# A change to a kernel

A Trainium2 kernel in Tile. Each change is traced through the code before it is run; then its result is given, and at the end why.

## The inputs

From the reference program:

~~~python
D_MODEL = 1024
BATCH = 1
SEQ = 512
DEPTH = 4
DEC_BATCH = 1
DEC_SEQ = 32
PAST_LEN = 256
CHUNK = 64
Q_BLOCK = 128
N_MIXERS = 3
N_A_LAYERS = (DEPTH + 2) // 3
N_B_LAYERS = (DEPTH + 1) // 3
N_C_LAYERS = DEPTH // 3
ROPE_THETA = 500000.0
EPS = 1e-6
D_SUB = 64
H_A = D_MODEL // (2 * D_SUB)
ROT_A = D_SUB // 4
H_B = 4
DQK_B = D_MODEL // (2 * H_B)
DV_B = D_MODEL // H_B
FORGET_BIAS = 3.0
H_C = 8
NOPE_C = 128
ROPE_C = 64
V_C = 128
Q_LORA = 384
KV_LORA = 256
D_FF = -(-8 * D_MODEL // (3 * 256)) * 256
kernel_name = 'hybrid_streaming_encoder_step'
~~~

The reference program's inputs, by name, type and shape:

~~~text
x_prompt: float32 [1, 512, 1024]
x_sample: float32 [1, 32, 1024]
c_prompt: float32 [1, 1024]
c_sample: float32 [1, 1024]
cache_a_k: float32 [2, 1, 256, 8, 128]
cache_a_v: float32 [2, 1, 256, 8, 128]
state_b_c: float32 [1, 1, 4, 128, 256]
state_b_n: float32 [1, 1, 4, 128]
state_b_m: float32 [1, 1, 4]
cache_c_kv: float32 [1, 1, 256, 256]
cache_c_kr: float32 [1, 1, 256, 64]
w_ada: float32 [4, 1024, 6144]
b_ada: float32 [4, 6144]
g_norm1: float32 [4, 1024]
g_norm2: float32 [4, 1024]
w_a_qkv: float32 [2, 1024, 3072]
a_lambda: float32 [2, 4, 64]
g_a_sub: float32 [2, 128]
w_a_o: float32 [2, 1024, 1024]
w_b_in: float32 [1, 1024, 3080]
b_b_gates: float32 [1, 8]
g_b_out: float32 [1, 1024]
w_b_out: float32 [1, 1024, 1024]
w_c_dq: float32 [1, 1024, 384]
g_c_q: float32 [1, 384]
w_c_uq: float32 [1, 384, 1536]
w_c_dkv: float32 [1, 1024, 320]
g_c_kv: float32 [1, 256]
w_c_ukv: float32 [1, 256, 2048]
w_c_o: float32 [1, 1024, 1024]
w_ffn_in: float32 [4, 1024, 5632]
w_ffn_out: float32 [4, 2816, 1024]
g_final: float32 [1024]
~~~

## The kernel

This version passes the check below. Parts that the changes do not touch are left out, as marked.

~~~python
import math
from contextlib import ExitStack, contextmanager
import concourse.bass as bass
import concourse.tile as tile
from concourse import mybir
from concourse._compat import with_exitstack
F32 = mybir.dt.float32
F32R = mybir.dt.float32r
AF = mybir.ActivationFunctionType
ALU = mybir.AluOpType
AX = mybir.AxisListType
PSUM = bass.MemoryType.PSUM
P = 128
D = 1024
KT = D // P
# ... lines 16 to 18 left out
T = SEQ + DEC
DEPTH = 4
NH = 8
# ... lines 22 to 29 left out
NEVER = float("inf")
EXP_LN, SILU = "natural_log_exp_and_others", "silu_and_others"
SPLITS = 5
NBH = 8
PACE = 1.0
MOVES = 2
RAWS = 6
LAG = 0.13
TO_PE = 0.13
BACK = 1.0
# ... lines 40 to 47 stand in the diff
        self.t = 0.0
        self.tasks = []
        self.n = 0
        self.wrote, self.read, self.busy, self.rings, self.prev = {}, {}, {}, {}, {}
        self.behind, self.first = {}, {}
        self.log, self.floor, self.idle = [], {}, []
        self.start, self.back = 0.0, BACK
    def spawn(self, prio, gen):
        self.n += 1
        self.tasks.append([prio, self.n, None, gen])
    def run(self):
        while self.tasks:
            self.fill()
            at = [(0.0 if k[2] is None else k[2](), k[0], k[1], k) for k in self.tasks]
            self.t = max(self.t, min(a[0] for a in at))
            assert self.t < NEVER, "no task can go on"
            k = min((a for a in at if a[0] <= self.t), key=lambda a: a[1:3])[3]
# ... lines 65 to 69 left out
    def later(self, gen):
        self.idle.append([gen, next(gen)])
    def fill(self, all_of_it=False):
        for k in list(self.idle):
            while k[1] is not None:
# ... lines 75 to 81 left out
            if k[1] is None:
                self.idle.remove(k)
    def note_down(self, t, issue):
        self.n += 1
        self.log.append((t, self.n, issue))
    def flush(self):
        self.log.sort(key=lambda a: a[:2])
        for _, _, issue in self.log:
            issue()
        self.log = []
        for eng, rows in self.busy.items():
            self.floor[eng] = max([self.floor.get(eng, 0.0)] + [b for _, b in rows])
    @contextmanager
    def not_before(self, done):
        keep, self.start = self.start, done
        yield
        self.start = keep
# ... lines 99 to 104 left out
    def spans(ap):
        row = ap.ap[0][0]
        p0, lo = divmod(ap.offset, row) if row else (0, ap.offset)
# ... lines 108 to 110 left out
        while len(dims) > 1 and len(los) * dims[0][1] <= 16:
            st, n = dims.pop(0)
            los = [a + i * st for a in los for i in range(n)]
        size = 1 + sum((n - 1) * st for st, n in dims)
# ... lines 115 to 117 left out
    def latest(table, ap):
        name, spans = Sched.spans(ap)
        t = 0.0
        for p0, p1, lo, hi, at in table.get(name, ()):
            if at > t and any(p0 < d and c < p1 and lo < b and a < hi for c, d, a, b in spans):
                t = at
        return t
    @staticmethod
    def note(table, ap, t):
        name, spans = Sched.spans(ap)
        rows = table.setdefault(name, [])
        for p0, p1, lo, hi in spans:
            rows[:] = [r for r in rows if not (p0 <= r[0] and r[1] <= p1 and lo <= r[2] and r[3] <= hi and r[4] <= t)]
            rows.append((p0, p1, lo, hi, t))
    def ring(self, key, bufs, name):
# ... lines 133 to 135 left out
        names.append(name)
# ... lines 137 to 140 left out
    def let_go(self, name):
        return max((r[4] for t in (self.wrote, self.read) for r in t.get(name, ())), default=0.0)
    def free(self, key, bufs):
        names = self.rings.get(key, [])
        return self.let_go(names[-bufs]) + TO_PE if len(names) >= bufs else 0.0
    def ready(self, *aps):
        return max(self.latest(self.wrote, a) for a in aps) + TO_PE
    def writable(self, ap):
        name = ap.tensor.name
        t = self.let_go(self.prev[name]) if name in self.prev else 0.0
        if name in self.behind and name not in self.first:
            if self.behind[name] not in self.first: print("ORDER", name, self.behind[name])
            t = max(t, self.first.get(self.behind[name], 0.0) + 1e-4)
        return max(t, self.latest(self.read, ap))
    def hole(self, eng, t, cost, take=True):
# ... lines 156 to 163 left out
        rows.append((t, t + cost))
        rows.sort()
        old = self.t - 150.0
        while rows and rows[0][1] < old:
            self.floor[eng] = max(self.floor.get(eng, 0.0), rows.pop(0)[1])
# ... lines 169 to 174 left out
    def begin(self, outs, t):
        for o in outs:
            self.first.setdefault(o.tensor.name, t)
    def done(self, outs, ins, read, wrote):
        for a in [*outs, *ins]:
            if getattr(self, "next", {}).get(a.tensor.name) in self.first:
                print("LATE", a.tensor.name, self.next[a.tensor.name], self.t)
        for a in ins:
            self.note(self.read, a, read)
        for o in outs:
            self.note(self.wrote, o, wrote)
# ... lines 186 to 191 left out
    def dma(self, eng, outs, ins, size, issue):
# ... lines 193 to 199 left out
        at = self.hole("DMA", t + ahead, max(size / 359e3, 0.06))
        if eng == "SP":
            t = at - ahead
        self.begin(outs, t)
        end = at + size / 359e3
# ... lines 205 to 207 left out
def on_chip(ap):
    return hasattr(ap, "offset") and not ap.tensor.name.startswith(("in_", "out_"))
class Engine:
    def __init__(self, eng, kind, sched):
        self.eng, self.kind, self.sched = eng, kind, sched
    def cost(self, name, args, kw, outs, ins):
# ... lines 214 to 219 left out
        if self.kind == "ACT":
            c = (0.05 if psum else 0.094) + n / 1200.0
            if name == "activation":
                if hasattr(kw.get("bias"), "offset") or hasattr(kw.get("scale"), "offset"):
# ... lines 224 to 232 left out
        c += 0.062 * sum(hasattr(kw.get(k), "offset") for k in ("scalar", "scalar1", "scalar2"))
        fast = name in ("tensor_scalar", "tensor_copy") and not psum and outs[0].dtype == F32
        return c + n / (1920.0 if fast else 960.0)
    def __getattr__(self, name):
        f = getattr(self.eng, name)
        def call(*args, **kw):
# ... lines 239 to 241 left out
            aps = [a for a in args if hasattr(a, "offset")]
            outs = aps[:1] + [v for k, v in kw.items() if k in ("out", "accum_out")]
            ins = aps[1:] + [v for k, v in kw.items() if k not in ("out", "accum_out") and hasattr(v, "offset")]
# ... lines 245 to 253 left out
class Tensor:
    def __init__(self, pe, sched):
        self.pe, self.sched = pe, sched
    def _held(self, out, lhs, rhs, passes, issue, turn=False):
# ... lines 258 to 270 left out
        at = max(s.t, s.ready(lhs, rhs), s.writable(out) + TO_PE)
        s.t = at + cost
        s.begin((out,), at)
        s.done((out,), (lhs, rhs), s.t + 0.2, s.t + 0.2)
        s.note_down(at, issue)
# ... lines 276 to 281 left out
def tile_trunk(ctx: ExitStack, tc: tile.TileContext, I, O):
    nc = tc.nc
    sched = Sched()
    V, S_, G = Engine(nc.vector, "DVE", sched), Engine(nc.scalar, "ACT", sched), Engine(nc.gpsimd, "POOL", sched)
    SP = Engine(nc.sync, "SP", sched)
    PE = Tensor(nc.tensor, sched)
    E = mybir.EngineType
    ctx.enter_context(tc.manual_schedule(engines={E.PE, E.DVE, E.Activation, E.Pool, E.SP}))
    at = -(-nc.sbuf_base // 32) * 32
    nc.alloc_sbuf_tensor("slots", [P, RAWS * D], F32)
    raws, los = (
        [nc.alloc_sbuf_tensor_at(f"{n}_{i}", [P, D], dt, offset=at + 4 * D * i).ap() for i in range(RAWS)]
# ... lines 294 to 299 stand in the diff
    pB = ctx.enter_context(tc.tile_pool(name="pB", bufs=1, space=PSUM))
    pO = ctx.enter_context(tc.tile_pool(name="pO", bufs=1, space=PSUM))
    uid = [0]
    def nm(s):
        uid[0] += 1
        return f"{s}_{uid[0]}"
    def ringed(t, pool, tag, bufs):
        sched.ring((id(pool), tag), bufs, t.tensor.name)
        return t
    class Banks:
        def __init__(self, n):
            self.last, self.shut = [None] * n, [True] * n
        def at(self, i):
            name = self.last[i]
            if name is None:
                return 0.0
            return sched.let_go(name) + TO_PE if self.shut[i] and name in sched.first else NEVER
        def free(self):
            return min(self.at(i) for i in range(len(self.last)))
        def get(self, kind):
            i = min(range(len(self.last)), key=self.at)
            assert self.at(i) < NEVER, "no bank"
            t = ringed(pB.tile([P, 512], F32, tag=f"b{i}", name=nm(kind)), pB, f"b{i}", 1)
            self.last[i], self.shut[i] = t.tensor.name, kind == "T"
            return t
        def done(self, *tiles):
            for t in tiles:
                if t.tensor.name in self.last:
                    self.shut[self.last.index(t.tensor.name)] = True
# ... lines 329 to 343 left out
    def t_need(*aps):
        return lambda: max(banks.free(), sched.ready(*aps))
    def need(*aps):
        return lambda: sched.ready(*aps)
# ... lines 348 to 351 left out
        def get():
            return ringed(pool.tile([P, *shape], F32, tag="S", name=nm("S")), pool, "S", bufs)
        get.free = lambda: sched.free((id(pool), "S"), bufs)
        return get
    def sb(pool, shape, tag, dt=F32, bufs=None):
        kw = {} if bufs is None else {"bufs": bufs}
        return ringed(pool.tile(list(shape), dt, tag=tag, name=nm(tag), **kw), pool, tag, bufs or 1)
    def const(name, shape):
        t = base.tile(list(shape), F32, name=f"c_{name}")
        SP.dma_start(out=t, in_=I[name])
# ... lines 362 to 364 left out
    def mul(out, a, b):
        V.tensor_tensor(out=out, in0=a, in1=b, op=ALU.mult)
    def add(out, a, b):
        V.tensor_tensor(out=out, in0=a, in1=b, op=ALU.add)
    def stt(out, a, s, b, op0, op1):
        return V.scalar_tensor_tensor(out=out, in0=a, scalar=s, in1=b, op0=op0, op1=op1)
    def act(out, x, f, bias=None, scale=None, accum=None):
        kw = {}
        if bias is not None:
            kw["bias"] = bias
        if scale is not None:
            kw["scale"] = scale
        if accum is not None:
            kw["accum_out"] = accum
        return S_.activation(out, x, f, **kw)
# ... lines 380 to 384 left out
    SP.dma_start(out=cT, in_=I["cT"])
    ident = base.tile([P, P], F32, name="ident")
    bada = base.tile([P, DEPTH, 48], F32, name="bada")
# ... lines 388 to 390 left out
    def base_constants():
        for t, n in ((ident, "ident"), (bada, "b_adaT"), (g1, "g1T"), (g2, "g2T"), (gfin, "gfT")):
            SP.dma_start(out=t, in_=I[n])
# ... lines 394 to 398 left out
    V.memset(ones_d, 1.0 / D)
# ... lines 400 to 404 left out
    def tables(name, after):
        with sched.not_before(after):
            S_.preload_act_table_set(name)
    tables(EXP_LN, last_silu)
    class Lock:
# ... lines 410 to 416 left out
        def drop(self):
            self.held = False
    def all_weights():
        stage, i = 0, 0
        for w in ordered_weights():
            if isinstance(w, int):
                stage, i = w, 0
                continue
            yield (w, G) if not isinstance(w, tuple) and (stage, i) in ON_POOL else w
            i += 1
    def ordered_weights():
# ... lines 428 to 440 stand in the diff
                yield I["w_bg"]
                for h in range(HB):
                    for z in range(6):
                        yield I["w_bh"][h, z]
                yield 10 * l + 1
                yield from (I["w_bo"][g, p] for g in range(2) for p in range(4))
            else:
                yield from (I["w_cdkv"][0], I["w_cdkv"][1], I["w_ckr"], (I["permC"], None), (I["ckvT"], None), *(I["w_cdq"][z] for z in range(3)))
                for h in range(NH):
                    yield I["w_ch"][h]
                    if h % 2 == 0:
                        yield I["w_cqr"][h // 2]
                yield 10 * l + 1
                yield from (I["w_co"][g, p] for g in range(2) for p in range(4))
            for bi in range(2):
                yield 10 * l + 2 + 2 * bi
                for t in range(11 * bi, 11 * bi + 11):
                    yield from (I["w_fin"][l, t, z] for z in range(2))
                yield 10 * l + 3 + 2 * bi
                for j in range(0, KT, 2):
                    yield from (I["w_fo"][l, bi, j], I["w_fl"][l, bi, j // 2], I["w_fo"][l, bi, j + 1])
# ... lines 462 to 473 stand in the diff
                self.before.append(last.get(i))
# ... lines 475 to 481 stand in the diff
            self.more()
        def first(self, n):
            for k in range(n):
                self.raws.append((raws[k], False))
                self.tiles.append((sb(wp, raws[k].shape, "wh", F32R, bufs=SPLITS), los[k], k))
                self.his.append(k)
            self.taken = n
            return self.tiles[:]
        def more(self, n=SPLITS):
            end = min(len(self.aps), self.taken + n)
            while True:
                k = len(self.tiles)
                if k < len(self.raws):
                    raw, eng = self.raws[k]
                    if eng is None:
                        self.tiles.append((raw, None, k))
                        continue
                    if len(self.his) < SPLITS or self.his[-SPLITS] in self.used:
                        hi = sb(wp, raw.shape, "wh", F32R, bufs=SPLITS)
                        lo = los[self.slot[k]][: raw.shape[0], : raw.shape[1]]
                        with sched.any_time():
                            split(hi, lo, raw, eng)
                        self.tiles.append((hi, lo, k))
                        self.his.append(k)
                        continue
                k = len(self.raws)
                if k >= end or not self.free(k):
                    break
                ap = self.aps[k]
                ap, eng = ap if isinstance(ap, tuple) else (ap, V)
                t = raws[self.slot[k]][: ap.shape[0], : ap.shape[1]]
                with sched.not_before(sched.let_go(t.tensor.name)):
                    SP.dma_start(out=t, in_=ap)
                self.raws.append((t, eng))
        def get(self, more=SPLITS + 1):
            self.taken += 1
            self.more(0)
            assert len(self.tiles) >= self.taken, "a weight that is held too long"
            w = self.tiles[self.taken - 1]
            self.more(more)
            return w
        def drop(self, *ws):
            self.used.update(w[2] for w in ws)
            self.more()
    feed = Feed(all_weights())
# ... lines 527 to 532 left out
    def units(us, started=False):
        n = len(us[0][1])
        for k in range(n):
            for ps, parts in us:
# ... lines 537 to 542 left out
                yield (lambda ps=ps, xx=xx: max(sched.writable(ps), sched.ready(*xx))) if k == 0 else need(*xx)
                prod(ps, w, xx, start=(k == 0), stop=(k == n - 1))
    pending = set()
    def hparts(w, a, b):
        return [(wk(w, k), (hh[:, k, a:b], hl[:, k, a:b]), lambda k=k: NEVER if (k, a) in pending else 0.0) for k in range(KT)]
    def h_units(ws, i, pss):
        a, b = HALVES[i]
        yield from units([(ps[:, : b - a], hparts(w, a, b)) for w, ps in zip(ws, pss)])
    mods = {}
    def mod_tile(l):
        mods[l] = sb(base, [P, 48, 2], "mod", bufs=2)
    def ada_rows(ps, raw, first=0):
# ... lines 555 to 572 stand in the diff
            SP.dma_start(out=raw, in_=I["w_adaT"][l, t])
            for s in range(2):
                yield "DVE", (raw,), 1.21
                V.tensor_tensor_reduce(
                    out=junk if s == 0 else raw,
                    in0=raw,
                    in1=sc[:, s],
                    scale=1.0,
                    scalar=bada[:, l, t : t + 1],
                    op0=ALU.mult,
                    op1=ALU.add,
                    accum_out=mods[l][:, t, s : s + 1],
                )
    def scale_of(l, which):
# ... lines 587 to 589 left out
        stt(a, mods[l][:, o : o + 8, :], 1.0, g[:, l, :, None].to_broadcast([P, KT, 2]), ALU.add, ALU.mult)
        return a
    class Norm:
        def __init__(self):
            self.ss = sb(nrm, [P, T], "ss", bufs=1)
            self.rs = sb(nrm, [P, T], "rs", bufs=1)
            self.last = {}
        def add(self, j, a, b, eng=None, whole=False, square=False):
            sq = sb(nrm, [P, 288], "sq", bufs=2)[:, : b - a] if j else self.ss[:, a:b]
# ... lines 599 to 604 left out
            if j == KT - 1 and not whole:
                self.last[a] = sq
            else:
                eng = eng or (G if j < KT - 2 else V)
                eng.tensor_tensor(out=self.ss[:, a:b], in0=self.ss[:, a:b], in1=sq[:, : b - a], op=ALU.add)
        def rstd(self, a, b):
            ps = t_bank()
            PE.matmul(ps[:, : b - a], ones_d, self.ss[:, a:b], start=True, stop=False)
            PE.matmul(ps[:, : b - a], ones_d, self.last[a][:, : b - a], start=False, stop=True)
            act(self.rs[:, a:b], ps[:, : b - a], AF.Ln, bias=eps)
            return act(self.rs[:, a:b], self.rs[:, a:b], AF.Exp, scale=-0.5)
        def half(self, i, am, sh, silu=False):
# ... lines 617 to 621 left out
            if b == T:
                bc = [P, KT, DEC]
                t = sb(nrm, bc, "hs", bufs=1)
                G.tensor_tensor(out=t, in0=x[:, :, c:b], in1=am[:, :, 1:2].to_broadcast(bc), op=ALU.mult)
                G.tensor_tensor(out=t, in0=t, in1=self.rs[:, None, c:b].to_broadcast(bc), op=ALU.mult)
                G.tensor_tensor(out=t, in0=t, in1=sh[:, :, 1:2].to_broadcast(bc), op=ALU.add)
                S_.copy(hh[:, :, c:b], t)
                G.tensor_tensor(out=hl[:, :, c:b], in0=t, in1=hh[:, :, c:b].bitcast(F32), op=ALU.subtract)
            for j in range(KT):
                at = self.column(j, a, c, 0, am, sh)
                pending.discard((j, a))
                yield lambda: at - PACE
        def column(self, j, a, b, side, am, sh):
            t = sb(nrm, [P, 256], "ht", bufs=4)[:, : b - a]
            at = stt(t, x[:, j, a:b], am[:, j, side : side + 1], self.rs[:, a:b], ALU.mult, ALU.mult)
            act(hh[:, j, a:b], t, AF.Identity, bias=sh[:, j, side : side + 1])
            stt(hl[:, j, a:b], t, sh[:, j, side : side + 1], hh[:, j, a:b], ALU.add, ALU.subtract)
            return at
    def residual(j, half, ps, gt):
        a, b = HALVES[half]
        c = min(b, SEQ)
        r = stt(x[:, j, a:c], ps[:, : c - a], gt[:, j, 0:1], x[:, j, a:c], ALU.mult, ALU.add)
        if b == T:
            r = stt(x[:, j, c:b], ps[:, c - a : b - a], gt[:, j, 1:2], x[:, j, c:b], ALU.mult, ALU.add)
# ... lines 646 to 649 left out
        def get(self):
            i, self.i = self.i % (5 + self.n), self.i + 1
            if i < 4:
                return (yield from mm_bank())
            if i == 4:
                return (yield from o_wait())
            yield self.sbank.free
            return self.sbank()
    def final_norm_task(norm, i, finish):
        a, b = HALVES[i]
        yield t_need(norm.ss[:, a:b], norm.last[a][:, : b - a])
        yield from finish(norm, i)
    def out_block(load, drop, parts, gt, get, order, norm=None, finish=None, gate=None):
        ws = {}
        final = {j: k for k, (j, _) in enumerate(order)}
        for k, (j, i) in enumerate(order):
            if gate is not None:
                yield gate[i]
            if j not in ws:
                ws[j] = load(j)
# ... lines 670 to 674 left out
            if final[j] == k:
                drop(j, ws.pop(j))
            if norm is not None:
                norm.add(j, a, b)
                if j == KT - 1:
                    pending.update((k, a) for k in range(KT))
                    sched.spawn(0, final_norm_task(norm, i, finish))
# ... lines 682 to 684 left out
    def paired():
        cache = {}
        def load(j):
            if j % 2 == 0:
                cache[j // 2] = feed.get()
            hi, lo, _ = cache[j // 2]
            o = (j % 2) * 512
            return hi[:, o : o + 512], lo[:, o : o + 512]
        def drop(j, w):
            if j % 2:
                feed.drop(cache[j // 2])
        return load, drop
    def ffn(l, finish, ada_queue):
        with ExitStack() as es:
            fp = es.enter_context(tc.tile_pool(name=f"ffn{l}", bufs=1, reuse_waits="tile"))
            gt = mods[l][:, 40:48, :]
            cyc = Cycle(s_pool(es, [512], 2))
            last = {}
            for bi, (t0, t1) in enumerate(((0, 11), (11, 22))):
# ... lines 704 to 717 left out
                while t < t1:
                    if ada_queue and bi == 0 and t == 2:
                        sc, junk = sb(fp, [P, 2, D], "sc"), sb(fp, [P, D], "junk")
                        G.dma_start(out=sc, in_=I["c_rep"])
                        act(sc, sc, AF.Silu)
                        sched.later(ada_dve(ada_queue, fp, sc, junk))
                    wide = 2 if t == 0 else 1
                    ts_ = range(t, t + wide)
                    ws = {q: [feed.get(), feed.get()] for q in ts_}
                    for i in range(2):
                        for q in ts_:
                            pss = []
                            for _ in range(2):
                                pss.append((yield from cyc.get()))
# ... lines 732 to 738 left out
                            if i == 1:
                                feed.drop(*ws[q])
# ... lines 741 to 744 left out
                def load(j):
                    w = feed.get()
                    if j % 2 == 0:
                        small[j] = small[j + 1] = feed.get()
                    return w, small[j], 3 * (j % 2)
                def drop(j, w):
                    feed.drop(w[0])
                    del small[j]
                    if j ^ 1 not in small:
                        feed.drop(w[1])
                def parts(w, a, b):
                    r = []
                    for k in range(11):
                        ww = wk(w[0], k) if k < 8 else wk(w[1], k - 8 + w[2])
                        uh, ul = u[t0 + k]
                        r.append((ww, (uh[:, a:b], ul[:, a:b])))
                    return r
                if bi == 1:
                    print("LEFT", [k[1] is not None for k in sched.idle])
                    sched.fill(True)
                if bi == 0:
                    yield from out_block(load, drop, parts, gt, cyc.get, BOTH)
                else:
                    yield from out_block(load, drop, parts, gt, cyc.get, last_by_half(2), Norm(), finish)
            sched.flush()
    def row_softmax(pool, ps, n, nk, scale, outs, masked):
# ... lines 771 to 776 left out
        V.tensor_scalar(out=mx[:, :n], in0=mx[:, :n], scalar1=-scale, scalar2=None, op0=ALU.mult)
        for s in range(n):
            act(outs[s], ps[:, s, :nk], AF.Exp, bias=mx[:, s : s + 1], scale=scale, accum=sm[:, s : s + 1])
# ... lines 780 to 783 left out
    def times_v(pool, pr, v, po):
# ... lines 785 to 795 left out
        for kt in range(4):
            yield need(*pts[kt])
            ks = slice(kt * P, (kt + 1) * P)
# ... lines 799 to 802 left out
    def sample_times_v(p, vs, lock, pt, out):
# ... lines 804 to 811 left out
        yield every(lock.free, o_free, need(pt))
        lock.take()
        po = o_bank()
        out.append(po)
        for h in range(4):
            c = slice(32 * h, 32 * h + 32)
# ... lines 818 to 820 left out
    class Progress:
        def __init__(self):
            self.at = {}
        def done(self, *key):
            self.at[key] = sched.t
        def count(self, *key):
            self.at[key] = self.at.get(key, 0) + 1
        def after(self, *keys):
            return lambda: 0.0 if all(k in self.at for k in keys) else NEVER
        def counted(self, n, *key):
            return lambda: 0.0 if self.at.get(key, 0) >= n else NEVER
# ... lines 832 to 834 left out
    def rope_task(pool, pr, key, ps, i, hi, lo, r, perm, cos, sin, bufs=2):
# ... lines 836 to 842 left out
        def rest():
# ... lines 844 to 850 left out
            add(r[:, a:b], r[:, a:b], t2)
            c = min(b, SEQ)
            split(hi[:, a:c], lo[:, a:c], r[:, a:c])
            if key is not None:
                pr.count(*key)
            if i == 1 and key is not None and key[0] in tails:
# ... lines 857 to 860 left out
    def layer_a(l, j, finish, early, first):
        lam_init = 0.8 - 0.6 * math.exp(-0.3 * l)
        with ExitStack() as es:
            ap = es.enter_context(tc.tile_pool(name=f"a{l}", bufs=1, reuse_waits="tile"))
            gt = mods[l][:, 16:24, :]
            pair = s_pool(es, [2, 512], 1)
            fetch = SP if first else G
            def at(shape, name, dt=F32):
                return ap.tile(list(shape), dt, name=f"a{l}_{name}")
            cos, sin, perm = at([P, T], "cos"), at([P, T], "sin"), at([P, P], "perm", F32R)
            gsub, nlam = at([P, 1], "gsub"), at([P, 1], "nlam")
            def constants(after=0.0):
                p = sb(ap, [P, 512], "p1", bufs=2)
                lam = p[:, :256].rearrange("p (a b) -> p a b", a=4)
                for t, src in ((cos, I["cosA"]), (sin, I["sinA"]), (gsub, I["gsubT"][j]), (lam, I["lam_rep"][j]), (p[:, 256 : 256 + P], I["permA"])):
                    fetch.dma_start(out=t, in_=src)
                S_.copy(perm, p[:, 256 : 256 + P])
                V.tensor_scalar(out=gsub, in0=gsub, scalar1=1.0 - lam_init, scalar2=None, op0=ALU.mult)
                lj, ls = at([P, 64], "lj"), at([P, 2], "ls")
                for s in range(2):
                    V.tensor_tensor_reduce(out=lj, in0=lam[:, 2 * s], in1=lam[:, 2 * s + 1], scale=1.0, scalar=0.0,
                                           op0=ALU.mult, op1=ALU.add, accum_out=ls[:, s : s + 1])
                with sched.not_before(after):
                    act(ls, ls, AF.Exp)
                V.tensor_scalar(out=nlam, in0=ls[:, 1:2], scalar1=ls[:, 0:1], scalar2=lam_init,
                                op0=ALU.subtract, op1=ALU.subtract)
            scale = 64 ** -0.5
            oT, o32, st, smp = {}, {}, {}, {}
# ... lines 889 to 895 stand in the diff
                    for g in range(2):
                        parts.append(sb(ap, [P, 512], tags[g], bufs=bufs))
                        SP.dma_start(out=parts[-1], in_=I["w_ada0"][i, :, 512 * g : 512 * g + 512])
                return parts
            def first_column(k, parts, am, norm):
                ps = mmb()
                for c in range(2):
                    for g in range(2):
                        yield need(parts[2 * c + g])
                        ada_rows(ps[:, c * P : (c + 1) * P], parts[2 * c + g], 4 * g)
                part = sb(nrm, [P, 256], "ht", bufs=4)[:, : 2 * P]
                S_.copy(part, ps[:, : 2 * P])
                yield need(part)
                for g in range(2):
                    PE.transpose(ps[:, (2 + g) * P : (3 + g) * P], part[:, g * P : (g + 1) * P], ident)
                s2 = sb(nrm, [P, 2, 2], "ada4", bufs=2)
                V.tensor_reduce(out=s2, in_=ps[:, 2 * P :].rearrange("p (c g s) -> p c s g", c=2, g=4)[:, :, 0:2, :], axis=AX.X, op=ALU.add)
                banks.done(ps)
                for t, g in ((KT + k, 0), (k, 1)):
                    V.tensor_scalar(out=mods[l][:, t, :], in0=s2[:, g], scalar1=bada[:, l, t : t + 1], scalar2=None, op0=ALU.add)
                V.tensor_scalar(out=am[:, k, :], in0=mods[l][:, KT + k, :], scalar1=1.0, scalar2=g1[:, l, k : k + 1], op0=ALU.add, op1=ALU.mult)
                sh = mods[l][:, 0:8, :]
                yield pg.after(("rs",))
# ... lines 919 to 922 left out
            def warm_up(ps):
                w = sb(ap, [P, 288], "xh", F32R, bufs=2)[:, :256]
                V.memset(w.bitcast(F32), 1.0)
                yield need(w)
                while sched.t < WARM:
                    PE.matmul(ps, w[:, :P], w, start=True, stop=True)
                    yield None
            def first_input(ws, am, norm, pss, past):
                for n in range(4):
                    SP.dma_start(out=x[:, 2 * n : 2 * n + 2], in_=I["xT"][:, 2 * n : 2 * n + 2])
                base_constants()
                quarter = [slice(256 * c, 256 * c + 256) for c in range(4)]
                def piece(c):
# ... lines 936 to 938 left out
                    SP.dma_start(out=two, in_=I["w_qkv"][0, 0, 0:2, :, cols].rearrange("z p n -> p z n"))
                    SP.dma_start(out=one_, in_=I["w_qkv"][0, 0, 2, :, cols])
                    return two[:, 0], two[:, 1], one_
                def cut(c, parts):
                    cols = quarter[c]
                    with sched.any_time():
                        for w, raw in zip(ws, parts):
                            split(w[0][:, cols], w[1][:, cols], raw, G if c else V)
                    pg.done("w", c)
                def sums():
                    for k in range(KT):
                        for i, (a, b) in enumerate(HALVES):
                            if i == 0:
                                norm.add(k, a, b, V, k == KT - 1, k < 3)
# ... lines 953 to 955 left out
                            yield need(sq)
                            PE.matmul(pss[1][0][:, : b - a], ones_d, sq, start=(k == 0), stop=(k == KT - 1))
                    a, b = HALVES[0]
                    yield need(norm.ss[:, a:b])
                    PE.matmul(pss[0][0][:, : b - a], ones_d, norm.ss[:, a:b], start=True, stop=True)
                    for i, (a, b) in enumerate(HALVES):
                        act(norm.rs[:, a:b], pss[i][0][:, : b - a], AF.Ln, bias=eps)
                        done = act(norm.rs[:, a:b], norm.rs[:, a:b], AF.Exp, scale=-0.5)
                    tables(SILU, done)
                    pg.done("rs")
                sched.spawn(0, sums())
# ... lines 967 to 969 left out
                for k in range(KT):
                    yield from first_column(k, rows.pop(k), am, norm)
# ... lines 972 to 977 left out
                for i in range(2):
                    SP.dma_start(out=sc[i], in_=I["c_rep"][:, i])
                    done = act(sc[i], sc[i], AF.Silu)
                tables(EXP_LN, done)
                constants(done + 1.3)
                feed.more()
                past()
            def project(h):
# ... lines 986 to 992 left out
                def past():
                    eng = fetch if h < 5 else G
                    eng.dma_start(out=ks[:, 0:PAST], in_=I["ckT"][j, g, :, h4])
                    eng.dma_start(out=vs[:, 0:2], in_=I["cv"][j, g, :, :, h4 * P : (h4 + 1) * P])
                if not (h == 0 and first):
# ... lines 998 to 1012 left out
                def tail_k(h):
                    S_.copy(smp[h][1][:, PAST:], st[h]["rk"][:, SEQ:])
                    G.dma_start(out=O["a_k"][j, h], in_=st[h]["rk"])
                tails["q"], tails["k"] = tail_q, tail_k
                def finish_unit(z, i, ps):
                    a, b = HALVES[i]
                    if z < 2:
                        n = "qk"[z]
                        sched.spawn(1, rope_task(ap, pg, (n, h), ps, i, *s[n], s["r" + n], perm, cos, sin))
# ... lines 1022 to 1025 left out
                    if i == 1:
                        G.dma_start(out=O["a_v"][j, h], in_=rv)
                        sched.spawn(1, turn_v())
# ... lines 1029 to 1041 left out
                if not (first and h == 0):
                    ws = [feed.get() for z in range(3)] if h == 0 else None
                else:
                    pp = pair()
                    pss = [[mmb() for _ in range(3)], [pp[:, 0, :], pp[:, 1, :], o_bank()]]
                    am = sb(base, [P, KT, 2], "amod", bufs=2)
                    norm = Norm()
                    ws = feed.first(3)
                    sched.spawn(0, first_input(ws, am, norm, pss, past))
                    sched.spawn(99, warm_up(pss[0][2][:, :256]))
                    for k in range(KT):
                        yield pg.after(("in", k), ("w", k // 2))
                        for i, (a, b) in enumerate(HALVES):
                            for w, ps in zip(ws, pss[i]):
                                w, xx, _ = hparts(w, a, b)[k]
                                yield need(*w, *xx)
                                prod(ps[:, : b - a], w, xx, start=(k == 0), stop=(k == KT - 1))
                    for i in range(2):
# ... lines 1060 to 1066 stand in the diff
                    constants()
                    for i in range(2):
                        pp = pair() if i else None
                        pss = [pp[:, 0, :], pp[:, 1, :], o_bank()] if i else [mmb() for _ in ws]
                        yield from h_units(ws, i, pss)
                        for z in range(3):
                            finish_unit(z, i, pss[z])
                    feed.drop(*ws)
                else:
                    for z in range(3):
                        w = feed.get()
                        if z == 2:
                            yield pg.after(("v", h - 1))
                        for i in range(2):
                            a, b = HALVES[i]
                            parts = hparts(w, a, b)
                            yield every(rope_free(2 if z < 2 else 9), banks.free, need(*parts[0][0], *parts[0][1]))
                            ps = mmb()
# ... lines 1085 to 1092 stand in the diff
                stt(p, p, rc[:, 0:1], p1, ALU.mult, ALU.add)
            def attend():
                for h in range(NH):
                    yield pg.counted(2, "q", h)
                    yield pg.counted(2, "k", h)
                    if h >= 2:
                        yield pg.after(("att", h - 2))
                    q, k = st[h]["q"], st[h]["k"]
                    pr = st[h]["pr"] = prob_tiles(ap)
                    for qt in range(4):
                        nk = (qt + 1) * P
                        qs = slice(qt * P, (qt + 1) * P)
                        yield every(pair.free, need(q[0][:, qs], q[1][:, qs], k[0][:, :nk], k[1][:, :nk]))
                        both = pair()
                        for i, (u, v) in enumerate(((0, 0), (1, 0), (0, 1))):
                            for s in range(2):
                                r = slice(64 * s, 64 * s + 64)
# ... lines 1110 to 1114 left out
            def weigh():
                for h in range(NH):
# ... lines 1117 to 1125 left out
                    sched.spawn(0, sub_norm(h, po, on))
            def sub_norm(h, po, on):
                if h >= 6:
                    yield pg.after(("proj", NH - 1))
                rs = sb(ap, [P, 512], "on", bufs=2)
# ... lines 1131 to 1133 left out
                act(rs, tp, AF.Ln, bias=eps, scale=float(D) / P)
                act(rs, rs, AF.Exp, scale=-0.5)
                if ("proj", NH - 1) in pg.at:
                    stt(on, po, gsub, rs, ALU.mult, ALU.mult)
# ... lines 1138 to 1140 left out
                else:
                    stt(o32[h][:, :SEQ], po, gsub, rs, ALU.mult, ALU.mult)
                    pg.done("kept", h)
                lock.drop()
            def attend_sample(g):
                nk = PAST + DEC
                hs = range(4 * g, 4 * g + 4)
                for h in hs:
                    yield pg.counted(2, "q", h)
                    yield pg.counted(2, "k", h)
                yield every(pair.free, need(*[t for h in range(4) for t in smp[4 * g + h][:2]]))
                ps = pair()
                for s in range(2):
                    r = slice(64 * s, 64 * s + 64)
                    for h in range(4):
                        qs, ks, _ = smp[4 * g + h]
# ... lines 1157 to 1165 left out
                ss = sb(ap, [P, 1], "ss1")
                on = sb(ap, [P, 288], "sp", bufs=2)[:, :P]
                act(on, po[:, :P], AF.Square, accum=ss)
                act(ss, ss, AF.Ln, bias=eps, scale=1.0 / P)
                act(ss, ss, AF.Exp, scale=-0.5)
                V.tensor_scalar(out=on, in0=po[:, :P], scalar1=ss, scalar2=None, op0=ALU.mult)
                lock.drop()
# ... lines 1173 to 1175 left out
                for h in range(4):
                    c = slice(32 * h, 32 * h + 32)
                    if g == 0:
                        V.tensor_scalar(out=o32[h][:, SEQ:], in0=tp[:, c], scalar1=gsub, scalar2=None, op0=ALU.mult)
# ... lines 1180 to 1182 left out
                    act(oh[:, SEQ:], tp[:, c], AF.Identity, scale=gsub)
                    stt(ol[:, SEQ:], tp[:, c], gsub, oh[:, SEQ:], ALU.mult, ALU.subtract)
                    pg.done("o", 4 + h, 2)
                pg.done("smp", g)
            sched.spawn(2, attend())
            sched.spawn(1, weigh())
            for g in range(2):
                sched.spawn(1, attend_sample(g))
            sched.spawn(1, mover(pg, oT, o32, {}))
# ... lines 1192 to 1199 stand in the diff
    def one_of(pair):
        def get():
            return pair()[:, 0, :]
        get.free = pair.free
        return get
    def head_blocks(oT, pg, gt, finish, cyc):
        for g in range(2):
            def parts(w, a, b):
                keys = ((0,),) if a == 0 else ((1,), (2,))
# ... lines 1209 to 1216 left out
    def mover(pg, oT, o32, until):
        yield pg.after(("proj", NH - 1))
        ends = []
        for h, i in [(h, i) for i in range(3) for h in range(4)] + [(h, i) for h in (4, 5) for i in range(2)]:
            key = ("kept", h, 2) if i == 2 else ("kept", h)
            yield lambda: 0.0 if ("o", h, i) in pg.at else pg.after(key, *until.get(h, ()))()
            if ("o", h, i) in pg.at:
                continue
            c = slice(SEQ, T) if i == 2 else slice(256 * i, 256 * i + 256)
            ends.append(split(oT[h][0][:, c], oT[h][1][:, c], o32[h][:, c]))
# ... lines 1227 to 1229 left out
    def layer_b(l, finish):
        with ExitStack() as es:
            bp = es.enter_context(tc.tile_pool(name="b", bufs=1, reuse_waits="tile"))
            gt = mods[l][:, 16:24, :]
# ... lines 1234 to 1237 left out
            def bconst(name, shape, src=None):
                t = bt(shape, name)
                SP.dma_start(out=t, in_=I[name] if src is None else src)
# ... lines 1241 to 1264 left out
            SP.dma_start(out=selH, in_=I["selH"])
            S_.copy(selHr, selH)
            m01, mneg = (sb(bp, [HB, T], "sg", bufs=4) for _ in range(2))
            for t, name in ((m01, "scan01"), (mneg, "scanneg")):
                SP.dma_start(out=t, in_=I[name])
# ... lines 1270 to 1276 left out
            def gates():
# ... lines 1278 to 1280 left out
                V.tensor_scalar(out=ig, in0=ig, scalar1=bg[:, 0:1], scalar2=None, op0=ALU.add)
                V.tensor_scalar(out=fx, in0=fx, scalar1=bg[:, 1:2], scalar2=None, op0=ALU.add)
# ... lines 1283 to 1286 left out
                stt(lf, fx, 0.0, e, ALU.min, ALU.subtract)
                V.tensor_tensor_scan(out=bcum, data0=m01, data1=lf, initial=0.0, op0=ALU.mult, op1=ALU.add)
# ... lines 1289 to 1291 left out
                V.tensor_tensor_scan(out=pm, data0=mneg, data1=u, initial=NEG, op0=ALU.add, op1=ALU.max)
# ... lines 1293 to 1301 left out
                V.tensor_tensor_scan(out=mseq[:, 1:nT], data0=um[:, :NCH], data1=gg[:, :NCH], initial=0.0,
                                     op0=ALU.max, op1=ALU.add)
# ... lines 1304 to 1310 left out
                add(mnew[:, 1:2], ml[:, NCH:], gg[:, NCH:])
                G.dma_start(out=O["b_m"], in_=mnew)
# ... lines 1313 to 1329 left out
                add(etmp, bcum, M)
# ... lines 1331 to 1365 left out
            def project(h):
# ... lines 1367 to 1371 left out
                if h < 2:
                    hT[h] = [(sb(bp, [P, T], "hTh", F32R, bufs=4), sb(bp, [P, T], "hTl", F32R, bufs=4)) for _ in range(2)]
# ... lines 1374 to 1381 left out
                s["sg"] = [sb(bp, [P, T], "sg", bufs=4) for _ in range(2)]
# ... lines 1383 to 1396 left out
                def v_unit(vt, i, ps):
# ... lines 1398 to 1404 left out
                    if i == 1:
                        sched.spawn(1, turn_v(vt))
                def turn_v(vt):
# ... lines 1408 to 1412 left out
                    d = slice(vt * P, (vt + 1) * P)
# ... lines 1414 to 1461 left out
            def out_rows(po, enm, n, R=slice(0, P)):
# ... lines 1463 to 1467 left out
                ss = sb(bp, [P, 1], "ssb", bufs=3)
# ... lines 1469 to 1650 left out
    def layer_c(l, finish):
        with ExitStack() as es:
            cp = es.enter_context(tc.tile_pool(name="c", bufs=1, reuse_waits="tile"))
# ... lines 1654 to 1679 left out
            class Latent:
# ... lines 1681 to 1691 left out
                def add(self, i, half, sq):
# ... lines 1693 to 1698 left out
                    if i == self.n - 1:
                        rs = sb(cp, [P, 288], "t2", bufs=1)
# ... lines 1701 to 1745 left out
            def slot(i):
# ... lines 1747 to 1877 left out
            def attend_sample(g):
# ... lines 1879 to 1883 left out
                for h in range(4):
                    o = ps[32 * h : 32 * h + 32, :nk]
                    r = slice(64 * (h % 2), 64 * (h % 2) + 64)
                    qs, ks, _ = smp[4 * g + h]
# ... lines 1888 to 1958 left out
def _layouts(d):
# ... lines 1960 to 2053 left out
    ss = np.zeros((HB, P), f)
# ... lines 2055 to 2075 left out
def kernel(**inputs):
# ... lines 2077 to 2081 left out
    I = {k: nc.dram_tensor(f"in_{k}", v.shape, mybir.dt.from_np(v.dtype), kind="ExternalInput").ap() for k, v in arrays.items()}
# ... lines 2083 to 2101 left out
~~~

## The check

Each version is built for the chip and then run in the instruction-level simulator with its race detector on. The run must end, and the outputs must be finite and agree with the reference within bounds. A version can fail by a data race, a semaphore race, a deadlock, NaN or inf, wrong values, a read of memory that it has not written, or a refusal by the build. The simulator fills memory that was never written with NaN and refuses most reads of bytes that still belong to an earlier tile. Tile gives a tile its slot at its first write; tiles of one tag take their slots in the order in which the code first writes them, while other ready work may be reordered; a deadlock over slots is found when the kernel is built.

## Change 1, to the kernel above

~~~diff
--- before.py
+++ after.py
@@ -40,8 +40,6 @@
 COLD = 7.0
 WARM = 16.0
 ON_POOL = {(10 * l + s, i) for s, i in ((0, 2), (1, 4), (1, 6), (2, 1), (2, 2)) for l in range(DEPTH)} - {(0, 2)}
-def EARLY(h, z):
-    return 0 if h == 0 else 2 if z == 2 and h < 4 else 1
 class Sched:
     same = {}
     def __init__(self):
@@ -294,6 +292,7 @@
         for n, dt in (("raw", F32), ("low", F32R))
     )
     Sched.same.update({lo.tensor.name: raw.tensor.name for raw, lo in zip(raws, los)})
+    ada = [nc.alloc_sbuf_tensor_at(f"ada_{i}", [P, D // 2], F32, offset=at + 4 * D * (RAWS - 3) + 2 * D * i).ap() for i in range(2)]
     base = ctx.enter_context(tc.tile_pool(name="base", bufs=1))
     wp = ctx.enter_context(tc.tile_pool(name="wp", bufs=4))
     nrm = ctx.enter_context(tc.tile_pool(name="nrm", bufs=1))
@@ -428,13 +427,7 @@
         for l in range(DEPTH):
             yield 10 * l
             if l % 3 == 0:
-                n = 16
-                for h in range(NH):
-                    for z in range(3):
-                        yield I["w_qkv"][l // 3, h, z]
-                        if l == 0:
-                            yield from ((I["w_adaT"][0, n + i], None) for i in range(EARLY(h, z)))
-                            n += EARLY(h, z)
+                yield from (I["w_qkv"][l // 3, h, z] for h in range(NH) for z in range(3))
                 yield 10 * l + 1
                 yield from (I["w_ao"][l // 3, g, p] for g in range(2) for p in range(4))
             elif l % 3 == 1:
@@ -462,12 +455,9 @@
     class Feed:
         def __init__(self, aps):
             self.aps, self.raws, self.tiles, self.used, self.taken, self.his = list(aps), [], [], set(), 0, []
-            n = NH * 3 + sum(EARLY(h, z) for h in range(NH) for z in range(3))
-            few = RAWS - 2
+            n, few = 3 * NH, RAWS - 3
             self.whole = False
-            self.slot = [k % few if k < n else (few + k - n if k < n + 2 else (k - 2) % few) for k in range(n + RAWS)]
-            while len(self.slot) < len(self.aps):
-                self.slot.append(self.slot[-RAWS])
+            self.slot = [k % few if k < n else (k - n + few) % RAWS for k in range(len(self.aps))]
             last = {}
             self.before = []
             for k, i in enumerate(self.slot):
@@ -475,7 +465,7 @@
                 last[i] = k
         def free(self, k):
             if self.before[k] is None:
-                return self.whole or self.slot[k] < RAWS - 2
+                return self.whole or self.slot[k] < RAWS - 3
             return self.before[k] in self.used
         def all_slots(self):
             self.whole = True
@@ -555,18 +545,24 @@
         for i in range(raw.shape[-1] // P):
             k, g = first + i, i % 4
             PE.matmul(ps[32 * g : 32 * g + 32, :], sT[:, k, :], raw[:, i * P : (i + 1) * P], start=(k < 4), stop=(k >= 4))
-    def ada_pool(t, w, sc, junk, pg):
-        yield need(w[0])
-        acc = sb(nrm, [P, 2, 2], "ada4", bufs=2)
-        for s in range(2):
+    def ada_pool(tiles, sc, junk, pg):
+        def load(t, i):
+            SP.dma_start(out=ada[i], in_=I["w_adaT"][0, t, :, 512 * i : 512 * i + 512])
+        for i in range(2):
+            load(tiles[0], i)
+        for t in tiles:
+            acc = sb(nrm, [P, 2, 2], "ada4", bufs=2)
             for i in range(2):
-                o = junk[i][:, :512]
-                c = slice(512 * i, 512 * i + 512)
-                G.tensor_tensor(out=o, in0=w[0][:, c], in1=sc[s][:, c], op=ALU.mult)
-                act(o, o, AF.Identity, accum=acc[:, s, i : i + 1])
-        stt(mods[0][:, t, :], acc[:, :, 0], bada[:, 0, t : t + 1], acc[:, :, 1], ALU.add, ALU.add)
-        feed.drop(w)
-        pg.count("ada")
+                yield need(ada[i])
+                for s in range(2):
+                    o = junk[s][:, :512]
+                    G.tensor_tensor(out=o, in0=ada[i], in1=sc[s][:, 512 * i : 512 * i + 512], op=ALU.mult)
+                    act(o, o, AF.Identity, accum=acc[:, s, i : i + 1])
+                if t != tiles[-1]:
+                    load(t + 1, i)
+            stt(mods[0][:, t, :], acc[:, :, 0], bada[:, 0, t : t + 1], acc[:, :, 1], ALU.add, ALU.add)
+        pg.done("ada")
+        feed.all_slots()
     def ada_dve(queue, pool, sc, junk):
         for l, t in queue:
             raw = sb(pool, [P, D], "ada", bufs=2)
@@ -889,7 +885,6 @@
             pg = Progress()
             lock = Lock()
             sc = raws[RAWS - 2 :]
-            junk = []
             def first_rows(k):
                 parts = []
                 for i, tags, bufs in ((KT + k, ("o32", "o32"), 6), (k, (("vh", "vl"), ("kh", "kl"))[k % 2], 2)):
@@ -1060,7 +1055,7 @@
                         for z in range(3):
                             finish_unit(z, i, pss[i][z])
                     feed.drop(*ws)
-                    junk.extend((sb(nrm, [P, T], "ss", bufs=1), sb(nrm, [P, T], "rs", bufs=1)))
+                    sched.spawn(1, ada_pool(early, sc, [sb(nrm, [P, T], n, bufs=1) for n in ("ss", "rs")], pg))
                 if h == 0 and first:
                     pass
                 elif h == 0:
@@ -1085,8 +1080,6 @@
                             yield from units([(ps[:, : b - a], parts)], True)
                             finish_unit(z, i, ps)
                         feed.drop(w)
-                        for _ in range(EARLY(h, z) if first else 0):
-                            sched.spawn(1, ada_pool(early.pop(0), feed.get(), sc, junk, pg))
                 pg.done("proj", h)
             def combine(p, p1, rc):
                 V.tensor_scalar(out=p1, in0=p1, scalar1=rc[:, 1:2], scalar2=nlam, op0=ALU.mult, op1=ALU.mult)
@@ -1192,8 +1185,7 @@
             for h in range(NH):
                 yield from project(h)
             if first:
-                yield pg.counted(24, "ada")
-                feed.all_slots()
+                yield pg.after(("ada",))
             yield from head_blocks(oT, pg, gt, finish, Cycle(one_of(pair), 1))
             yield pg.after(("smp", 1))
             sched.flush()
~~~

### Trace

1. The diff, hunk by hunk.
- H1 removes `EARLY`.
- H2 adds `ada_0`, `ada_1`: raw SBUF tensors [128, 512] fp32 at `at + 4*D*(RAWS-3) + 2*D*i`, placed after `Sched.same.update`.
- H3 takes the `w_adaT[0]` items out of layer 0's weight stream.
- H4 sets `n, few = 24, 3` and a new `slot` formula.
- H5: `free` opens only slots below 3 before `whole`.
- H6 rewrites `ada_pool` as one task over `tiles`: half loads into `ada[i]`, Pool multiply into `junk[s]`, ACT accumulate into `acc` (tag "ada4", bufs 2), then `pg.done("ada")`, `feed.all_slots()`.
- H7 removes the `junk` list.
- H8 spawns `ada_pool(early, sc, [ss, rs tiles], pg)` after head 0.
- H9 removes the per-head spawns.
- H10 waits on `pg.after(("ada",))` and drops `feed.all_slots()` there.

2. Placement of `ada`. Slot i starts at `at + 4096*i`. `ada_0` covers at+12288 to at+14336 and `ada_1` covers at+14336 to at+16384. Together they are exactly slot 3, the bytes of `raw_3` and `low_3`. The range is inside "slots" (24576 bytes), so no space is added. It stops where `sc = raws[4:]` begins, at+16384.

3. Slot formula. For k < 24 the slots run 0,1,2,0,..., with k=23 giving 2. Then k=24 gives 3, k=25 gives 4, k=26 gives 5, k=27 gives 0, and k=30 gives 3. `before` is None for k = 0,1,2,24,25,26. `before[27]` = 21 and `before[30]` = 24. `first(3)` takes raws 0..2, matching slots 0..2. Slot 3 is never written under its raw name before k=24, and k=24 needs `self.whole`.

4. Can the trace-time scheduler stall on three slots? Head 0 holds 0..2 until `feed.drop(*ws)`, which frees k=3,4,5. Later heads take one weight and drop it before the next `get`, so k needs only k-3 used. `his[-SPLITS]` is k-5, also used. After head 7, the layer waits on `pg.after(("ada",))`. `done("ada")` stores key `("ada",)`, which `after(("ada",))` tests. `all_slots()` follows `pg.done` with no yield between, so k=24 is open before `head_blocks` calls `get`. No stall.

5. Tiles and indices. The old code counted 24 tiles from n=16, that is t = 16..39. The sum of `EARLY` was 4·3 + 3·4 = 24, which agrees. The line that builds `early` is left out. The old `early.pop(0)` was paired with consecutive `w_adaT` items, so `t + 1` is the next tile. On trip t=16 both halves are preloaded. On a middle trip, t=27, `load(28, i)` follows both reads of `ada[i]`. On t=39 no load is issued. `acc[:, s, i]` is written for all four (s, i) before `stt` reads `acc[:, :, 0]` and `acc[:, :, 1]`. Column ranges of `ada[i]` and `sc[s][:, 512*i:...]` match. The values equal the old ones.

6. Operands and neighbours. Pool reads SBUF `ada` and `sc` and writes SBUF `junk`, so it touches no PSUM. `junk[s][:, :512]` fits in [128, 544]. On Pool, consecutive multiplies write `junk[0]`, `junk[1]`, `junk[0]`; each rewrite follows the ACT read of that same tile. `load(t+1, i)` overwrites `ada_i` after reads under the same name, a dependency that Tile tracks. `sc` is written by the DMA and Silu in `first_input`. The head-0 loop does not wait for that tail in the printed lines, so trace order is checked next.

7. Is `sc` written before `ada_pool` reads it? The spawn follows `feed.drop(*ws)`, which follows all k with `("in", k)`. The printed `sc` loads come after the k loop in `first_input` with no printed yield, and that task has priority 0. Lines 972 to 977 are left out. The reads are under the names `raw_4`, `raw_5`, the same as the writes. No fault follows from the printed lines.

8. Handing slot 3 from `ada` to the feed. The first access under the raw name is in `more`:
`t = raws[self.slot[k]][...]`, `with sched.not_before(sched.let_go(t.tensor.name)): SP.dma_start(out=t, in_=ap)` for k=24, `w_ao[0,0,0]` into `raw_3`.
- `let_go("raw_3")` is the maximum over `wrote` and `read` rows under that name. `Sched.same` maps only `low_i` to `raw_i`; `ada_0` and `ada_1` are allocated after that update and are not added. Nothing has been noted under `raw_3`, so `let_go` returns 0.0.
- For slots 4 and 5 the reads of `sc` are noted under `raw_4` and `raw_5`, so those DMAs are placed after the last multiply. Slot 3 gets no such bound.
- Instructions are not issued when traced: `note_down(t, issue)` logs them and `flush` sorts by time. The `raw_3` DMA is timed from the DMA hole.

9. Last trip by hand. At t=39, i=1, `need(ada[1])` resumes at time t0 ≥ the modelled landing of `ada_1`. The two Pool multiplies are logged no earlier than the modelled landing of `ada_1`. The second starts only after the first's cost, over a microsecond for 512 elements at Pool's rate, and each waits for ACT's read of its `junk` tile from the i=0 half. With no yield, `all_slots()` reaches `more` (its last line is in the unchanged tail), and the DMA is logged in the first free DMA hole, which no `ada` read holds back and which may lie before t0. If `end` holds it back, it is logged at a later `get` or `drop`. The SP DMA therefore sorts before at least the s=1 read of `ada_1`, and it writes all 4096 bytes.

10. Two cases follow, and the printed lines cannot separate them because the builder's handling of overlapping names is not shown.
- Tile tracks by name. Then no semaphore links Pool's reads of `ada_i` to the SP write of `raw_3`. The Trainium skill, "Trainium Architecture — The Big Picture", states that engines run independently and are ordered only through semaphores. SP's earlier `load(39, 1)` waited only for trip 38's reads. The result is an unordered write against a read.
- Tile tracks by address. Then the order it enforces is the logged one, and a late multiply reads `w_ao` bytes, which corrupts `mods[0][:, 39]` or is refused as another tensor's data. The `raw`/`low` aliases rely on some such handling, with `Sched.same` keeping their log order right. `ada` lacks that entry.
- An escape exists only if the left-out timing in `dma` places the DMA after both multiplies; no printed line does so.

11. Removed waits. The removed `feed.drop(w)` in `ada_pool` had gated slot reuse through `before[k] in self.used` and `let_go` under the raw name. Nothing replaces it for slot 3. `counted(24, "ada")` is replaced by `after`, which still keeps `gt = mods[0][:, 16:24]` traced after its writes.

12. Forecast. Counts, slots, shapes and values close. The open fault is the reuse of slot 3: the DMA into `raw_3` overwrites bytes that Pool reads as `ada_0`/`ada_1`, and `let_go("raw_3")` does not see those reads. The expected first failure is a data race between that DMA and the last multiplies. Wrong values or a refused read come second.

Verdict before the run: it fails with a data race (chance of passing: 36 in 100).

### Result

The version read memory that it had not written, or went out of bounds.

~~~text
RuntimeError: Attempt to read data for sbuf tensor ada_0_69 (id: 19) accessed memory that's potentially conflicting with
  - raw_3_60 (line 291, id: 10)
~~~

## Trying a fix

Steps 8 and 9 found this. A read under `ada_0` meets bytes that belong to `raw_3`, which shares slot 3, while `let_go("raw_3")` holds no row from the `ada` reads. Steps 9 and 10 expected `ada_1` to be hit; the message names `ada_0`. One tensor name must cover both uses.

~~~diff
--- before.py
+++ after.py
@@ -293,5 +293,5 @@
     )
     Sched.same.update({lo.tensor.name: raw.tensor.name for raw, lo in zip(raws, los)})
-    ada = [nc.alloc_sbuf_tensor_at(f"ada_{i}", [P, D // 2], F32, offset=at + 4 * D * (RAWS - 3) + 2 * D * i).ap() for i in range(2)]
+    ada = [raws[RAWS - 3][:, D // 2 * i : D // 2 * (i + 1)] for i in range(2)]
     base = ctx.enter_context(tc.tile_pool(name="base", bufs=1))
     wp = ctx.enter_context(tc.tile_pool(name="wp", bufs=4))
~~~

As two column halves of `raw_3`, the buffers keep their bytes. Every load and multiply is noted under the name that `let_go` and Tile use, so the feed's first DMA into slot 3 sorts after the last reads. The halves keep separate column spans, so neither waits falsely for the other. No space is added. The main risk left is a second fault, likely in `first_input`, if `ada_pool` is traced before `sc` is filled. Chance of passing: 82 in 100.

The patched version passed the check.

The pass confirms that slot 3 is handed over safely once its name is shared; it was not run on a chip. The patch cures the fault and gives up only the separate tensor names. "Steps 9 and 10 expected `ada_1`" is false: step 10 writes `ada_i`. "One tensor name must cover both uses" is too strong: `low_i` keeps its own name through `Sched.same`. The `sc` risk did not show.

## Why change 1 failed

The check refuses most reads of bytes that another tensor's later write has taken, as it does for bytes of an earlier tile, and `flush` issues by modelled time. Before the change the ada tiles were read under `raw_i`, `low_i` was mapped by `Sched.same`, and `feed.drop(w)` gated reuse. A chip would likely be harmed too: the multiply would take `w_ao` bytes for `w_adaT`.

The trace in hindsight. Steps 2 to 8 recount correctly and found the cause, with a harmless overstatement: step 8 places the DMAs into slots 4 and 5 "after the last multiply", but the one into `raw_4` is bound only by the last multiply that reads `sc[0]`. Step 12 ranked the outcomes wrongly: "The expected first failure is a data race". It favoured step 10's case "Tile tracks by name" without testing it. Step 11's "Nothing replaces it for slot 3" is too strong: `free(24)` still waits for `self.whole`, which `all_slots()` sets only after the last `ada` reads are traced. What slot 3 lost is the bound in time from `let_go`.

The printed code spoke against that case. A feed DMA that reuses the slot of a split weight overwrites `low_i`, which PE reads under another name. No printed line writes a semaphore by hand, yet the kernel passes the race detector. Overlapping names were therefore likely ordered as issued, which leaves the refused read as the outcome to expect.

Step 9 gave only "at least the s=1 read of `ada_1`". `need(ada[1])` tests only writes, so the i=0 multiplies can also be logged after the DMA. The trace named no second fault, and the pass of the patched version shows none.

To carry over. When a change aliases a new tensor name onto a slot in a kernel that sorts its own issue order, check that the slot's next write is timed after the last read under the new name. If it can be issued earlier, expect a read of another tensor's bytes.
